# A change to a kernel

A Trainium2 kernel in raw Bass. Each change is traced through the code before it is run; then its result is given, and at the end why.

## The inputs

From the reference program:

~~~python
D_MODEL = 1024
BATCH = 1
SEQ = 512
DEPTH = 2
SSD_D_INNER = D_MODEL
SSD_HEADDIM = 64
SSD_HEADS = SSD_D_INNER // SSD_HEADDIM
SSD_GROUPS = 2
SSD_STATE = 128
SSD_CONV = 5
SSD_CHUNK = 128
MLSTM_D = D_MODEL
MLSTM_HEADS = 8
MLSTM_HEADDIM = MLSTM_D // MLSTM_HEADS
MLSTM_CHUNK = 128
GLA_HEADS = 4
GLA_DK = D_MODEL // 2
GLA_DV = D_MODEL
GLA_HEAD_DK = GLA_DK // GLA_HEADS
GLA_HEAD_DV = GLA_DV // GLA_HEADS
GLA_RANK = 16
GLA_TAU = 16.0
GLA_CHUNK = 64
FFN_DIM = 11 * D_MODEL // 4
FFN_CONV = 3
NORM_EPS = 1e-6
SSD_XBC = SSD_D_INNER + 2 * SSD_GROUPS * SSD_STATE
L0_SPLITS = (SSD_D_INNER, SSD_XBC, 2 * SSD_HEADS, MLSTM_D, MLSTM_D, MLSTM_D, MLSTM_D, 4 * MLSTM_HEADS)
L0_IN = sum(L0_SPLITS)
L0_MIX = SSD_D_INNER + MLSTM_D
L1_SPLITS = (GLA_DK, GLA_DK, GLA_DV, GLA_DV, 2 * GLA_RANK)
L1_IN = sum(L1_SPLITS)
N_EVEN_LAYERS = (DEPTH + 1) // 2
N_ODD_LAYERS = DEPTH // 2
DEPTH_2 = 1
N_HEADS_A = 8
N_KV_HEADS_A = 2
HEAD_DIM_A = 64
IDX_HEADS = 8
IDX_DIM = 64
def setup_inputs(seed=0):
    out = dict(first_inputs(seed))
    for name, value in second_inputs(seed + 1).items():
        if name != "x":
            out[name + "_2"] = value
    return out
def setup_inputs(seed=0):
    import zlib
    import numpy as np
    out = dict(_drawn_inputs(seed))
    spreads = {}
    factors = {'ab_ig_bias': 4.478,
     'g_mix_2': 3.355,
     'b_gate_2': 8.0,
     'g_qa_2': 7.997,
     'g_ka_2': 8.0,
     'g_idx_k_2': 6.44,
     'conv_b_2': 21.535,
     'ln_g_2': 13.498,
     'ln_b_2': 35.763,
     'g_mem_2': 8.0,
     'g_qm_2': 8.0,
     'g_km_2': 8.0,
     'b_rg_2': 64.0,
     'b_re_2': 54.226,
     'g_ffn_2': 5.93}
    for name, (base, spread) in spreads.items():
        noise = np.random.default_rng([zlib.crc32(name.encode()), seed]).standard_normal(out[name].shape)
        drawn = base * np.exp(spread * noise) if base else spread * noise
        out[name] = jnp.asarray(drawn.astype(out[name].dtype))
    for name, factor in factors.items():
        out[name] = (out[name] * factor).astype(out[name].dtype)
    return out
~~~

## The kernel

This version passes the check below. Parts that the changes do not touch are left out, as marked.

~~~python
from contextlib import ExitStack
import numpy as np
import concourse.bass as bass
from concourse import mybir
F32 = mybir.dt.float32
F32R = mybir.dt.float32r
U32 = mybir.dt.uint32
I32 = mybir.dt.int32
ALU = mybir.AluOpType
ACT = mybir.ActivationFunctionType
AX = mybir.AxisListType
P = 128
T = 512
NT = T // P
D = 1024
KD = D // P
BANK = 512
# ... lines 18 to 33 left out
GLA_H, GLA_DK, GLA_DV, GLA_RANK, GLA_TAU, GLA_L = 4, 128, 256, 16, 16.0, 64
# ... lines 35 to 44 left out
NE, EPG, NG, EF = 32, 8, 4, 256
# ... lines 46 to 57 left out
        self.sem, self.base = sem, 0
# ... lines 59 to 72 left out
    k.nc, k.A = nc, A
    seen = {}
    def sb(name, shape, dt=F32, to=ctx):
        seen[name] = seen.get(name, 0) + 1
        name = name if seen[name] == 1 else f"{name}_{seen[name]}"
        return to.enter_context(nc.sbuf_tensor(name, shape, dt))
    def signal(name):
        return Signal(ctx.enter_context(nc.semaphore(name)))
    k.new_count = signal
    k.ps = ctx.enter_context(nc.psum_tensor("ps", [P, NBANKS, BANK], F32))
# ... lines 83 to 85 left out
    k.ident = sb("ident", [P, P])
# ... lines 87 to 95 left out
    k.up_loaded = [signal("up_loaded0"), signal("up_loaded1")]
# ... lines 97 to 108 left out
    k.x_ready = signal("x_ready")
    k.w_hi_ready, k.w_lo_ready, k.h_hi_ready, k.h_lo_ready, k.products = (
        signal(name) for name in ("w_hi_ready", "w_lo_ready", "h_hi_ready", "h_lo_ready", "products"))
# ... lines 112 to 120 left out
    k.sb = signal("step_sb")
# ... lines 122 to 124 left out
def load_weights(k, sp, w, width=None):
    s = sum(k.asked) % 2
    tiles, cols = w.shape[0] // P, w.shape[1]
# ... lines 128 to 136 left out
def setup(k, first, xn, extra, extra_loaded):
    nc, A = k.nc, k.A
    rows = k.h[:, :, :].rearrange("p a b -> p (a b)")[:, 0:7 * P].rearrange("p (g c) -> p g c", g=7)
# ... lines 140 to 224 left out
def norm_rows(k, dve, src, xn, tiles, loaded=None):
# ... lines 226 to 242 left out
def norm_to_cm(k, src, gain, dst, xn, tiles=NT, rows_done=False, loaded=None):
# ... lines 244 to 278 left out
def rest(engine, lo, whole, hi):
    return engine.tensor_tensor(lo, whole, hi.bitcast(F32), ALU.subtract)
def product(nc, out, left, right, start, stop, **more):
    nc.tensor.matmul(out, left[0], right[0], start=start, stop=False, **more)
    nc.tensor.matmul(out, left[0], right[1], start=False, stop=False, **more)
    return nc.tensor.matmul(out, left[1], right[0], start=False, stop=stop, **more)
PIECES = 3
PER_CM = KD // 2
def project(k, jobs, src=None, tiles=NT, after=(), cold=False, vector=None, scalar=None, load=None, split=True, depth=PIECES, held=None, fresh=True, fill=0):
# ... lines 288 to 295 left out
    for j, (w, layout, _) in enumerate(jobs):
        first, cols = len(accs), w.shape[1]
# ... lines 298 to 334 left out
    def part(buffer, p):
        j, rows, cols = pieces[p]
        t, n = rows.stop - rows.start, cols.stop - cols.start
        return buffer[:, p % depth, 0:t * n].rearrange("p (t n) -> p t n", t=t)
    with ExitStack() as own:
# ... lines 340 to 357 left out
        def _(pe):
            fill_wait(k, NBANKS - 1, 2)
            ready, turned = 0, 0 if fresh else KD
            for j, n, rows, p in groups:
# ... lines 362 to 370 left out
                for c in rows:
# ... lines 372 to 379 left out
                    if c >= turned:
                        turned = c + 1
# ... lines 382 to 449 left out
def project_out(k, lhs, tiles, w, gain, next_gain, after=(), scratch=None, x_back=None):
# ... lines 451 to 474 left out
    with ExitStack() as own:
# ... lines 476 to 494 left out
        def _(pe):
            def tile(n, t):
                for half in range(2):
                    last = product(nc, k.ps[:, 2 * t + half, :], [h[:, n % ROWS_HELD, t * P:(t + 1) * P] for h in (l_hi, l_lo)],
                                   [h[:, n % ROWS_HELD, half * BANK:(half + 1) * BANK] for h in (w_hi, w_lo)], n == 0, n == tiles - 1,
                                   skip_group_check=True)
# ... lines 501 to 509 left out
            def turned(t):
# ... lines 511 to 527 left out
        def _(act):
# ... lines 529 to 539 left out
            def result(t):
                if gain is not None:
                    act.wait_ge(*k.products(bulk + t + 1))
                    root_of(t, whole(t), ss, root, k.root_ready)
# ... lines 544 to 551 left out
        def _(dve):
# ... lines 553 to 560 left out
            def result(t):
                if gain is None:
                    dve.wait_ge(*k.products(bulk + t + 1))
                    nc.vector.tensor_tensor(k.x[:, t, :], k.x[:, t, :], whole(t), ALU.add).then_inc(k.x_ready.sem, 1)
                    return
                dve.wait_ge(*k.root_ready(t + 1))
                nc.vector.reciprocal(ss[:, t:t + 1], root[:, t:t + 1])
                dve.drain()
                nc.vector.scalar_tensor_tensor(out=scratch[:, t, :], in0=whole(t), scalar=ss[:, t:t + 1], in1=k.gpost[:, :],
                                               op0=ALU.mult, op1=ALU.mult)
                dve.drain()
                nc.vector.tensor_tensor(k.x[:, t, :], k.x[:, t, :], scratch[:, t, :], ALU.add).then_inc(k.x_ready.sem, 1)
# ... lines 573 to 584 left out
    for signal in (k.w_hi_ready, k.w_lo_ready, k.h_hi_ready, k.h_lo_ready):
        signal.close(tiles)
    k.products.close(bulk + NT)
    for signal in (k.x_ready, k.mean_ready, k.turned_read):
        signal.close(NT)
    for signal in (k.norm_ready, k.acc_ready):
# ... lines 591 to 684 left out
class Stream:
# ... lines 686 to 689 left out
        self.after, self.done = [], []
# ... lines 691 to 731 left out
    def rest(self, dve, p):
        k = self.k
        dve.wait_ge(*k.w_hi_ready(p + 1))
        rest(k.nc.vector, self.part(1, p), self.raw(p), self.part(0, p)).then_inc(k.w_lo_ready.sem, 1)
# ... lines 736 to 781 left out
def front(k, g, keep, b):
# ... lines 783 to 836 left out
    with nc.Block(no_gpsimd_drain=True) as block:
# ... lines 838 to 863 left out
        def _(pe):
# ... lines 865 to 895 left out
            def scores():
                pe.wait_ge(*conv_ready(XT))
                pe.wait_ge(*x_read(4))
                for grp in range(2):
                    for c in range(NT):
                        last = nc.tensor.matmul(k.ps[:, 6 + grp, chunk(c)], b.bc[:, grp, chunk(c)], b.bc[:, 2 + grp, chunk(c)], start=True, stop=True,
                                                skip_group_check=True)
# ... lines 903 to 922 left out
            def mixed(n):
# ... lines 924 to 930 left out
                for j in range(4):
                    at = slice((hg * 4 + j) * SSD_P, (hg * 4 + j + 1) * SSD_P)
                    last = nc.tensor.matmul(k.ps[:, 6, at], b.wt[:, n % 2, chunk(j)], b.xdt[:, 2 * grp + d, at], start=(n % 4 == 0 and j == 0), stop=(n % 4 == 3),
                                            skip_group_check=True)
                last.then_inc(y_done.sem, 1)
            def carried(q, which):
# ... lines 937 to 939 left out
                before = sum(len(ways(m // 2)) for m in range(q)) + which
# ... lines 941 to 1072 left out
        def _(dve):
# ... lines 1074 to 1194 left out
            def carried(q, which):
# ... lines 1196 to 1198 left out
                before = sum(len(ways(m // 2)) for m in range(q)) + which
# ... lines 1200 to 1229 left out
            rest(nc.vector, b.dtg_w[1][:, :, :], b.dtg_raw[:, :, :], b.dtg_w[0][:, :, :]).then_inc(dtg_lo.sem, 1)
# ... lines 1231 to 1294 left out
def mlstm_gates(k, g, r):
# ... lines 1296 to 1302 left out
    with nc.Block(no_gpsimd_drain=True) as block:
# ... lines 1304 to 1337 left out
        def _(dve):
# ... lines 1339 to 1371 left out
            nc.vector.tensor_tensor(r.diag[:, :].rearrange("h (n q) -> h n q", n=H), spread(so[:, :, :, :].rearrange("h s d c -> h (s d c)").rearrange("h (o q) -> h o q", o=1), [H, H, 4 * NT]),
                                    spread(k.ident[0:H, 0:H].rearrange("h (n o) -> h n o", o=1), [H, H, 4 * NT]), ALU.mult).then_inc(k.vc.sem, 1)
# ... lines 1374 to 1399 left out
def mlstm_states(k, r, k_cm, v, cst, kw, o, o_dram):
# ... lines 1401 to 1409 left out
    with nc.Block(no_gpsimd_drain=True) as block:
# ... lines 1411 to 1440 left out
        def _(act):
            act.wait_ge(*k.da(1))
            nc.scalar.copy(r.nm_rows[0:H, :, :], r.nm[:, :, :]).then_inc(k.sa.sem, 1)
            act.wait_ge(*k.da(2))
            nc.scalar.copy(r.si_rows[0:H, :, :], r.si[:, :, :]).then_inc(k.sa.sem, 1)
# ... lines 1446 to 1497 left out
def mlstm_mix(k, g, r, q_cm, k_cm, v, cst, hm, o, sq, ms, b, first_out):
# ... lines 1499 to 1501 left out
    NUM, S, SI, ARG = 0, 3, (4, 7), 5
# ... lines 1503 to 1509 left out
    with nc.Block(no_gpsimd_drain=True) as block:
# ... lines 1511 to 1514 left out
        def _(pe):
# ... lines 1516 to 1521 left out
            def rows(n):
# ... lines 1523 to 1678 left out
    nc, A, sb = k.nc, k.A, k.alloc
# ... lines 1680 to 1779 left out
def load_up(k, sp, w, s, at):
    wt = w.rearrange("(t p) n -> p t n", p=P)
    for half in range(2):
        sp.dma_start(up_slot(k, s)[:, :, half, :], wt[:, :, bass.ds(at + half * FFN, P)]).then_inc(k.up_loaded[s].sem, 16)
# ... lines 1784 to 1790 left out
def ffn(k, layer, gain, next_gain, after):
# ... lines 1792 to 1812 left out
    def wait(engine, signal, i, per, more):
        sem, base = signal(0)
        engine.wait_ge(sem, i * per + (base + more))
# ... lines 1816 to 1820 left out
    def down_parts(n):
        at = [0, 4 * D, 7 * D, 10 * D, 13 * D][n % ROWS_HELD]
        rows, left = area[:, at:at + 2 * D], area[:, at + 2 * D:at + 3 * D]
# ... lines 1824 to 1835 left out
    with ExitStack() as own:
# ... lines 1837 to 1860 left out
        def _(pe):
# ... lines 1862 to 1872 left out
            def tile(n, t):
                rows, left = down_parts(n)
# ... lines 1875 to 1878 left out
            def turned(t):
# ... lines 1880 to 1918 left out
        def _(act):
            def split(i, s):
                wait(act, k.up_loaded[s], i, 32, 32)
                for half in range(2):
                    nc.scalar.copy(up_part(0, s, half), up_slot(k, s)[:, :, half, :]).then_inc(k.w_hi_ready.sem, 1)
# ... lines 1924 to 1935 left out
            def split_down(n):
                if n % 4 == 0:
                    act.wait_ge(k.loaded[landed[n // 4][0]].sem, landed[n // 4][1])
                act.wait_ge(*k.products(FT - 1 if n == 0 else FT if n < ROWS_HELD else FT + n - ROWS_HELD + 1))
                act.wait_ge(*k.vb(2 + n + 1))
                rows, left = down_parts(n)
                nc.scalar.copy(rows[0], down_raw(n)).then_inc(k.w_hi_ready.sem, 1)
                nc.scalar.copy(left[0], g_cm[:, n, :]).then_inc(k.h_hi_ready.sem, 1)
# ... lines 1944 to 1947 left out
            def result(t):
                act.wait_ge(*k.products(FT + bulk + t + 1))
                root_of(t, whole(t), ss, root, k.root_ready)
            def norm(t):
                act.wait_ge(*k.x_ready(t + 1))
                root_of(t, k.x[:, t, :], ss2, root2, k.mean_ready)
            def read_out(t):
                act.wait_ge(*k.acc_ready(2 * t + 1))
                nc.scalar.copy(*turned_half(t, 0)).then_inc(k.turned_read.sem, 1)
            split(0, 0)
            for c in range(KD):
                nc.scalar.copy(h_hi[:, c, :], k.h[:, c, :]).then_inc(k.h_hi_ready.sem, 1)
# ... lines 1960 to 1969 left out
        def _(dve):
            def remainders(i, s):
                for half in range(2):
                    wait(dve, k.w_hi_ready, i, 4, 2 * s + half + 1)
                    rest(nc.vector, up_part(1, s, half), up_slot(k, s)[:, :, half, :], up_part(0, s, half)).then_inc(k.w_lo_ready.sem, 1)
            def down_remainders(n):
                rows, left = down_parts(n)
                dve.wait_ge(*k.w_hi_ready(2 * FT + n + 1))
                rest(nc.vector, rows[1], down_raw(n), rows[0]).then_inc(k.w_lo_ready.sem, 1)
                dve.wait_ge(*k.h_hi_ready(KD + n + 1))
                rest(nc.vector, left[1], g_cm[:, n, :], left[0]).then_inc(k.h_lo_ready.sem, 1)
# ... lines 1981 to 2000 left out
            def result(t):
                dve.wait_ge(*k.root_ready(t + 1))
                nc.vector.reciprocal(ss[:, t:t + 1], root[:, t:t + 1])
                dve.drain()
                nc.vector.scalar_tensor_tensor(out=scratch[:, t, :], in0=whole(t), scalar=ss[:, t:t + 1], in1=k.gpost[:, :],
                                               op0=ALU.mult, op1=ALU.mult)
                dve.drain()
                nc.vector.tensor_tensor(k.x[:, t, :], k.x[:, t, :], scratch[:, t, :], ALU.add).then_inc(k.x_ready.sem, 1)
# ... lines 2009 to 2021 left out
            for c in range(KD):
                dve.wait_ge(*k.h_hi_ready(c + 1))
                rest(nc.vector, h_lo[:, c, :], k.h[:, c, :], h_hi[:, c, :]).then_inc(k.h_lo_ready.sem, 1)
# ... lines 2025 to 2034 left out
    for signal in (k.sa, k.sb, k.va):
# ... lines 2036 to 2043 left out
    for signal in (k.root_ready, k.x_ready, k.mean_ready, k.turned_read):
        signal.close(NT)
    for signal in (k.norm_ready, k.acc_ready):
# ... lines 2047 to 2062 left out
def gla_stream(k, jobs, b):
    nc = k.nc
    H, W = GLA_H, GLA_DV
    S = 1.0 / GLA_TAU
# ... lines 2067 to 2097 left out
    with nc.Block(no_gpsimd_drain=True) as block:
# ... lines 2099 to 2134 left out
        def _(pe):
# ... lines 2136 to 2145 left out
            def decay(i):
# ... lines 2147 to 2152 left out
                rows = slice(32 * d, 32 * d + GLA_RANK)
                nc.tensor.matmul(k.ps[:, 4 + i % 2, :], b.w2[rows, h * P:(h + 1) * P], b.glr[rows, :], start=True, stop=True).then_inc(decayed.sem, 1)
            def turn(u):
# ... lines 2156 to 2163 left out
                last.then_inc(turned.sem, 1)
            def scores(h):
# ... lines 2166 to 2170 left out
                for d in range(2):
                    for t in range(NT):
                        last = nc.tensor.matmul(k.ps[:, 4 + d, tok(t)], b.kd[:, tile(d, h), tok(t)], b.q_in[:, tile(d, h), tok(t)], start=True, stop=True,
                                                skip_group_check=True)
                    last.then_inc(scored.sem, 1)
            def states(g):
# ... lines 2177 to 2180 left out
                for h, d, c, _ in moves(g):
                    rows = slice((c % 2) * GLA_L, (c % 2 + 1) * GLA_L)
# ... lines 2183 to 2247 left out
        def _(act):
            def evacuate(a):
# ... lines 2250 to 2253 left out
                if j < 2:
                    nc.scalar.copy(b.v[:, t, j * BANK:(j + 1) * BANK], st.bank(a)).then_inc(k.acc_free.sem, 1)
                else:
                    nc.scalar.activation(b.r[:, a - 16, :], st.bank(a), ACT.Silu).then_inc(k.acc_free.sem, 1)
# ... lines 2258 to 2267 left out
            nc.scalar.copy(b.glr_w[0], k.glr_raw[:, :, :]).then_inc(glr_hi.sem, 1)
            for c in range(KD):
                nc.scalar.copy(b.h_hi[:, c, :], k.h[:, c, :]).then_inc(k.h_hi_ready.sem, 1)
                if c in (2, 5):
                    st.cast(act, c // 3, 1)
            for p in range(NP + 1):
                if p + LA < NP:
                    st.cast(act, p + LA, 1)
                if p == 0:
                    act.wait_ge(*k.products(1))
                    nc.scalar.copy(b.glr[:, :], k.ps[0:GLR_W, 7, :]).then_inc(glr_ready.sem, 1)
# ... lines 2279 to 2307 left out
                if p in TURNS:
                    u = TURNS[p]
                    d, h = order[u]
                    act.wait_ge(*turned(u + 1))
                    nc.scalar.copy(b.kw[:, u, :], k.ps[:, 4 + u % 2, :]).then_inc(kwt_ready.sem, 1)
# ... lines 2313 to 2320 left out
        def _(dve):
# ... lines 2322 to 2387 left out
            rest(nc.vector, b.glr_w[1], k.glr_raw[:, :, :], b.glr_w[0]).then_inc(glr_lo.sem, 1)
            for c in range(KD):
                dve.wait_ge(*k.h_hi_ready(c + 1))
                rest(nc.vector, b.h_lo[:, c, :], k.h[:, c, :], b.h_hi[:, c, :]).then_inc(k.h_lo_ready.sem, 1)
# ... lines 2392 to 2438 left out
    nc, A, sb = k.nc, k.A, k.alloc
# ... lines 2440 to 2470 left out
def attends(k, causal, memory, s, pt):
    nc = k.nc
    A, M = causal, memory
# ... lines 2474 to 2477 left out
    first = {(kind.heads, t): min(n for n, u in enumerate(units) if u[0] is kind and u[1] == t) for kind in (A, M) for t in range(NT)}
# ... lines 2479 to 2481 left out
    A.at, M.at = 0, NT * A.heads
    A.bank, M.bank = lambda t: AV + t % 2, lambda t: MV
# ... lines 2484 to 2491 left out
    with nc.Block(no_gpsimd_drain=True) as block:
        @block.tensor
        def _(pe):
# ... lines 2495 to 2499 left out
            def turned(n):
# ... lines 2501 to 2572 left out
        def _(act):
            def out(n):
                kind, t, h = units[n]
                if kind is A:
# ... lines 2577 to 2579 left out
                    nc.scalar.copy(pt[:, n % 2, 0:kind.keys_of(t)], k.ps[:, TB + n % 2, 0:kind.keys_of(t)]).then_inc(k.sb.sem, 1)
# ... lines 2581 to 2626 left out
    half = HD // 2
# ... lines 2628 to 2673 left out
def turn_heads(k, rot, cm, index, padded, km, km_cm):
    nc = k.nc
    alone = [(PAIR_K + 2 * g + side, NQ + g, side) for g in range(NKV) for side in range(2)] + [(INDEX + PAIR_KI + side, QK_HEADS + NIDX, side) for side in range(2)]
    def turned(c):
# ... lines 2678 to 2680 left out
    tiles = PAIRS + MH
    with nc.Block(no_gpsimd_drain=True) as block:
# ... lines 2683 to 2688 left out
        def _(dve):
# ... lines 2690 to 2692 left out
            for c in range(1, tiles, 2):
                dve.wait_ge(*k.pa(c + 1))
                nc.vector.tensor_copy(*turned(c)).then_inc(k.vb.sem, 1)
# ... lines 2696 to 2718 left out
        def _(act):
            for c in range(0, tiles, 2):
                act.wait_ge(*k.pa(c + 1))
                nc.scalar.copy(*turned(c)).then_inc(k.sa.sem, 1)
# ... lines 2723 to 2773 left out
    tiles = range(1, NT)
    for step in range(TOPK // 8):
# ... lines 2776 to 2852 left out
def merge(k, branches, weights, gates, tmp, after, held):
# ... lines 2854 to 2868 left out
    with ExitStack() as own:
# ... lines 2870 to 2905 left out
        def _(dve):
            def remainders(p):
# ... lines 2908 to 2910 left out
                rest(nc.vector, w_lo[:, p % PIECES, :], raw(p), w_hi[:, p % PIECES, :]).then_inc(k.w_lo_ready.sem, 1)
# ... lines 2912 to 2933 left out
        def _(act):
            for p, (b, c) in enumerate(pieces):
# ... lines 2936 to 2940 left out
                nc.scalar.copy(w_hi[:, p % PIECES, :], raw(p)).then_inc(k.w_hi_ready.sem, 1)
# ... lines 2942 to 2958 left out
def mixers2(k, next_gain, after):
    nc, A, sb = k.nc, k.A, k.alloc
# ... lines 2961 to 2966 left out
    with ExitStack() as c:
# ... lines 2968 to 3059 left out
        turned = scratch[:, 0:NT, :]
# ... lines 3061 to 3083 left out
def route(k, wr, r, rows, rows_dram, prefetch):
# ... lines 3085 to 3089 left out
    with nc.Block(no_gpsimd_drain=True) as block:
        @block.sync
        def _(sp):
            sp.dma_start(rows_dram.rearrange("(t p) d -> p t d", p=P), rows).then_inc(k.param_loaded.sem, 16)
# ... lines 3094 to 3103 left out
        def _(pe):
            pe.wait_ge(*k.weights_loaded(32))
            for t in range(NT):
                for c in range(KD):
                    last = nc.tensor.matmul(k.ps[:, 0, t * n:(t + 1) * n], k.h[:, c, t * P:(t + 1) * P], wr[:, c, :], start=(c == 0), stop=(c == KD - 1),
                                            skip_group_check=True)
            last.then_inc(k.pa.sem, 1)
        @block.vector
        def _(dve):
            def first(out, values, top, w, fall):
# ... lines 3114 to 3165 left out
            nc.scalar.activation(ex[:, :, 0:NG], ex[:, :, 0:NG], ACT.Exp).then_inc(k.sa.sem, 1)
            act.wait_ge(*k.va(2))
            nc.scalar.activation(m2[:, :, :], m2[:, :, :], ACT.Exp).then_inc(k.sa.sem, 1)
    k.ga.close(1)
    k.pa.close(1)
    k.va.close(2)
    k.sa.close(2)
    k.param_loaded.close(16)
    k.weights_loaded.close(32)
SLOTS = 2 * T
ROWS = 96
# ... lines 3177 to 3182 stand in the diff
        @block.sync
        def _(sp):
            sp.wait_ge(*k.sa(1))
            sp.dma_start(y_dram[NE * ROWS:, :].rearrange("(s p) d -> p s d", p=ROWS),
                         zeros[0:ROWS, :].rearrange("p (o d) -> p o d", o=1).to_broadcast([ROWS, NB - NE, D])).then_inc(y_zeroed, 16)
        @block.tensor
        def _(pe):
            ps = k.ps[:, 0, :]
            for t in range(NT):
                for before in range(t):
                    nc.tensor.matmul(ps[:, t * NE:(t + 1) * NE], k.ones[:, :], r.both[:, before, :], start=(before == 0), stop=False, skip_group_check=True)
                nc.tensor.matmul(ps[:, t * NE:(t + 1) * NE], k.tri[0][:, :], r.both[:, t, :], start=(t == 0), stop=True, skip_group_check=True)
            for t in range(NT):
                nc.tensor.matmul(ps[:, NT * NE:(NT + 1) * NE], k.ones[:, :], r.both[:, t, :], start=(t == 0), stop=(t == NT - 1), skip_group_check=True)
            nc.tensor.matmul(ps[:, (NT + 1) * NE:(NT + 1) * NE + 1], k.tri[0][:, :], k.ones[:, 0:1], start=True, stop=True,
                             skip_group_check=True).then_inc(k.pa.sem, 1)
            pe.wait_ge(*k.va(1))
            for n in range(2 * NT):
                last = nc.tensor.matmul(k.ps[0:ROWS, 1, 0:NB], r.is_slot[:, n, :], r.is_block[:, n, :], start=(n == 0), stop=(n == 2 * NT - 1))
            last.then_inc(k.pb.sem, 1)
        @block.vector
        def _(dve):
            nc.vector.memset(zeros[:, :], 0.0).then_inc(k.sa.sem, 1)
# ... lines 3206 to 3270 left out
            nc.vector.tensor_scalar(r.before_last[:, :], r.count[:, :], -1.0, None, ALU.add)
            nc.vector.tensor_scalar(r.expert[:, :], r.expert_f[:, :, 0], float(NE - 1), None, ALU.min)
            dve.wait_ge(*k.pb(1))
            nc.vector.tensor_copy(r.token[0:ROWS, :], k.ps[0:ROWS, 1, 0:NB])
    k.pa.close(1)
    k.va.close(1)
    k.pb.close(1)
    k.sa.close(1)
def at_block(n, times=1, more=0):
    if isinstance(n, tuple):
        return n[0] * (2 * times) + (n[1] * times + more)
# ... lines 3282 to 3296 stand in the diff
        step(0)
        step(1)
        with engine.Fori(1, NB // 2 - 1) as i:
            with engine.If(i <= before):
                step((i, 0, NB))
                step((i, 1, NB))
        step((before, 2, 4))
        step((before, 3, 4))
    def later(n, d):
# ... lines 3306 to 3311 stand in the diff
            def expert_of(n):
# ... lines 3313 to 3320 stand in the diff
                return isinstance(n, tuple) and n[1] >= 2 and n[2] == 4
            def store(n):
                sp.wait_ge(e.y_ready, at_block(n, 1, 1))
# ... lines 3324 to 3342 stand in the diff
        def _(pool):
            def step(n):
                s = side(n)
                if not early(n, 2):
                    pool.wait_ge(e.turned, at_block(n, 1, -1))
                nc.gpsimd.tensor_copy(e.slot_token[0:ROWS, s:s + 1], r.token[0:ROWS, bass.ds(at_block(n), 1)] if isinstance(n, tuple) else r.token[0:ROWS, n:n + 1])
                pool.drain()
                nc.gpsimd.indirect_dma_start(e.rows[0:ROWS, s, :], None, rows_dram, bass.IndirectOffsetOnAxis(ap=e.slot_token[0:ROWS, s:s + 1], axis=0))\
                    .then_inc(e.gathered[s], 16)
            each_block(pool, pair_before_last(nc.gpsimd), step)
            pool.drain()
        @block.tensor
        def _(pe):
            def turn_rows(n):
                s = side(n)
                pe.wait_ge(e.gathered[s], pair(n, 16))
# ... lines 3359 to 3377 stand in the diff
                pe.wait_ge(e.hid_split, at_block(n, 1, 1))
                if not early(n, 1):
                    pe.wait_ge(e.y_ready, at_block(n))
                for half in range(2):
                    for j in range(FTE):
                        last = product(nc, k.ps[0:ROWS, YB + half, :], [h[:, s, j * ROWS:(j + 1) * ROWS] for h in (e.hid_hi, e.hid_lo)],
                                       [w[:, s, j, half * BANK:(half + 1) * BANK] for w in (e.dn_hi, e.dn_lo)], j == 0, j == FTE - 1)
                last.then_inc(e.down_done, 1)
            def step(n):
                if inside(n, 1):
                    first(later(n, 1))
# ... lines 3389 to 3407 stand in the diff
                if not early(n, 2):
# ... lines 3409 to 3479 stand in the diff
    tiles = out.rearrange("o (t p) d -> p (o t) d", p=P)
    with nc.Block(no_gpsimd_drain=True) as block:
        @block.gpsimd
        def _(pool):
            for n in range(2 * NT):
                at = (n % 2) * NT + n // 2
                nc.gpsimd.indirect_dma_start(picked[:, n, :], None, y_dram, bass.IndirectOffsetOnAxis(ap=r.row[:, at:at + 1], axis=0))\
                    .then_inc(r.row_picked[n], 16)
            for n in range(2 * NT):
                pool.wait_ge(r.row_picked[n], 16)
            pool.drain()
# ... lines 3491 to 3513 left out
def moe(k, out):
    nc, A, sb = k.nc, k.A, k.alloc
    with ExitStack() as c:
# ... lines 3517 to 3519 left out
        r.lg, r.ex, r.oneg, r.m1, r.m2, r.one1, r.one2, r.tmp, r.both = (
            sb("moe_" + name, [P, NT, w], to=c) for name, w in (("logits", NG + NE), ("ex", NG), ("group", NG), ("share1", 1), ("share2", 1),
                                                                ("one1", NE), ("one2", NE), ("tmp", 2), ("both", NE)))
# ... lines 3523 to 3525 left out
        r.blocks, r.end, r.start = (sb("moe_" + name, [P, NE], to=c) for name in ("blocks", "block_end", "block_start"))
# ... lines 3527 to 3530 left out
        r.total = sb("moe_total", [P, 1], to=c)
        r.row = sb("moe_row", [P, 2 * NT], I32, to=c)
        r.token_id = sb("moe_token_id", [P, NT], to=c)
        r.is_slot = sb("moe_is_slot", [P, 2 * NT, ROWS], to=c)
        r.is_block = sb("moe_is_block", [P, 2 * NT, NB], to=c)
        r.ended = sb("moe_ended", [P, NB, NE], to=c)
        r.expert_f = sb("moe_expert_f", [P, NB, 1], to=c)
        r.expert = sb("moe_expert", [P, NB], I32, to=c)
        r.pairs = sb("moe_pairs", [P, NB // 2], to=c)
        r.count = sb("moe_count", [P, 1], to=c)
        r.before_last = sb("moe_before_last", [P, 1], I32, to=c)
# ... lines 3542 to 3562 stand in the diff
        rows_dram = nc.dram_tensor("normalised_rows", (T, D), F32, kind="Internal").ap()
# ... lines 3564 to 3570 stand in the diff
        experts(k, r, rows_dram, y_dram, up, dn, e)
        picked = k.ring[:, :, :].rearrange("p s n -> p (s n)").rearrange("p (n d) -> p n d", n=2 * NT)
        combine(k, r, y_dram, picked, out)
def build(nc, A, out):
    with ExitStack() as ctx:
        k = open_kernel(nc, ctx, A)
        k.ytmp = k.alloc("y_tmp", [P, NT, D])
        with ExitStack() as early:
            k.glr_raw = k.alloc("gate_rows_w", [P, KD, GLR_W], to=early)
            layer0(k, A["norm_g"][0, 2], [ffn_first(k, 0)])
# ... lines 3581 to 3586 left out
    half = HD // 2
# ... lines 3588 to 3604 left out
~~~

## The check

Each version is built for the chip and then run in the instruction-level simulator with its race detector on. The run must end, and the outputs must be finite and agree with the reference within bounds. A version can fail by a data race, a semaphore race, a deadlock, NaN or inf, wrong values, a read of memory that it has not written, or a refusal by the build. The simulator fills memory that was never written with NaN and refuses most reads of bytes that still belong to an earlier tile.

## Change 1, to the kernel above

~~~diff
--- before.py
+++ after.py
@@ -3177,6 +3177,12 @@
 MOST = -(-T // ROWS)
 NB = 2 * -(-(NE + SLOTS // ROWS) // 2)
 FTE = EF // P
+WHOLE = 2
+SPLITS = (KD - WHOLE) // 2
+SPLIT_ROWS, WHOLE_ROWS = slice(0, SPLITS), slice(SPLITS, KD // 2)
+X_SPLIT = ((0, NT), (NT, KD - WHOLE))
+def up_rows(w):
+    return w.rearrange("e (t p b) n -> e p t (b n)", p=P, b=2)
 def place(k, r, zeros, y_dram, y_zeroed):
     nc = k.nc
     with nc.Block(no_gpsimd_drain=True) as block:
@@ -3282,15 +3288,17 @@
     return n * times + more
 def experts(k, r, rows_dram, y_dram, up, dn, e):
     nc, A = k.nc, k.A
-    wu = A["w_up_2"][0].rearrange("e (t p) n -> e p t n", p=P)
+    wu = up_rows(A["w_up_2"][0])
     wd = A["w_down_2"][0].rearrange("e (t p) n -> e p t n", p=P)
-    XB, UB, YB = 0, 2, 4
+    XB, UB, YB, HB = 0, 2, 4, 6
     def side(n):
         return n[1] % 2 if isinstance(n, tuple) else n % 2
     def early(n, before):
         return not isinstance(n, tuple) and n < before
     def pair(n, per):
         return n[0] * per + (n[1] // 2 + 1) * per if isinstance(n, tuple) else (n // 2 + 1) * per
+    def pairs_before(n):
+        return n[0] * 16 + 16 * (n[1] // 2) if isinstance(n, tuple) else 16 * (n // 2)
     def pair_before_last(queue):
         return queue.value_load(r.before_last[0:1, 0:1], min_val=0, max_val=NB // 2 - 2)
     def each_block(engine, before, step):
@@ -3306,6 +3314,13 @@
         return (n[0], n[1] + d, n[2]) if isinstance(n, tuple) else n + d
     def inside(n, d):
         return n[1] + d < n[2] if isinstance(n, tuple) else n + d >= 0
+    def up_runs(ap):
+        return ap.rearrange("p (t b) n -> p t (b n)", b=2)
+    def turned_x(first, last):
+        half = first // NT
+        return k.ps[:, XB + half, (first % NT) * ROWS:(last - half * NT) * ROWS].rearrange("p (c m) -> p c m", m=ROWS)
+    def turned_hidden():
+        return k.ps[:, HB, 0:FTE * ROWS]
     with nc.Block(no_gpsimd_drain=True) as block:
         @block.sync
         def _(sp):
@@ -3313,8 +3328,8 @@
                 at = at_block(n)
                 one = r.expert[0:1, bass.ds(at, 1)] if isinstance(n, tuple) else r.expert[0:1, at:at + 1]
                 return nc.sync.value_load(one, min_val=0, max_val=NE - 1)
-            def load_up(n, expert):
-                sp.dma_start(up[side(n)], wu[bass.ds(expert, 1)].rearrange("o p t n -> p (o t) n")).then_inc(e.up_loaded[side(n)], 16)
+            def load_up(n, expert, tiles, signal):
+                sp.dma_start(up_runs(up[side(n)])[:, tiles, :], wu[bass.ds(expert, 1)].rearrange("o p t n -> p (o t) n")[:, tiles, :]).then_inc(signal[side(n)], 16)
             def load_down(n, expert):
                 sp.dma_start(dn[side(n)], wd[bass.ds(expert, 1)].rearrange("o p t n -> p (o t) n")).then_inc(e.down_loaded[side(n)], 16)
             def of_last_pair(n):
@@ -3324,19 +3339,22 @@
                 sp.dma_start(y_dram[bass.ds(at_block(n, ROWS), ROWS), :] if isinstance(n, tuple) else y_dram[n * ROWS:(n + 1) * ROWS, :],
                              e.y[0:ROWS, side(n), :]).then_inc(e.y_ended if of_last_pair(n) else e.y_stored[side(n)], 16)
             def step(n):
-                if inside(n, -1) and inside(n, 1):
-                    expert = expert_of(later(n, 1))
-                    sp.wait_ge(e.down_split, at_block(n))
-                    load_down(later(n, 1), expert)
-                if inside(n, 2):
+                more = inside(n, 2)
+                if more:
                     expert = expert_of(later(n, 2))
-                    sp.wait_ge(e.up_done, at_block(n, 1, 1))
-                    load_up(later(n, 2), expert)
-                if inside(n, -1):
-                    store(later(n, -1))
+                    sp.wait_ge(e.up_split, at_block(n, SPLITS, SPLITS))
+                    load_up(later(n, 2), expert, SPLIT_ROWS, e.up_loaded)
+                if inside(n, -2):
+                    store(later(n, -2))
+                if more:
+                    sp.wait_ge(e.whole_done, at_block(n, 1, 1))
+                    load_up(later(n, 2), expert, WHOLE_ROWS, e.whole_loaded)
+                    sp.wait_ge(e.down_split, at_block(n, 1, 1))
+                    load_down(later(n, 2), expert)
             before = pair_before_last(nc.sync)
             sp.wait_ge(e.y_zeroed, 16)
             each_block(sp, before, step)
+            store((before, 2, 4))
             store((before, 3, 4))
             sp.wait_ge(e.y_ended, 32)
         @block.gpsimd
@@ -3359,19 +3377,32 @@
                 if not early(n, 1):
                     pe.wait_ge(e.x_ready, at_block(n))
                 for c in range(KD):
-                    last = nc.tensor.transpose(k.ps[:, XB + c // NT, (c % NT) * ROWS:(c % NT + 1) * ROWS], e.rows[0:ROWS, s, c * P:(c + 1) * P], k.ident[0:ROWS, 0:ROWS])
+                    features = e.rows[0:ROWS, s, (c // 2) * 2 * P:(c // 2 + 1) * 2 * P].rearrange("r (p b) -> r b p", b=2)[:, c % 2, :]
+                    last = nc.tensor.transpose(k.ps[:, XB + c // NT, (c % NT) * ROWS:(c % NT + 1) * ROWS], features, k.ident[0:ROWS, 0:ROWS])
                 last.then_inc(e.turned, 1)
             def first(n):
                 s = side(n)
+                out = k.ps[0:ROWS, UB + s, :]
                 pe.wait_ge(e.x_ready, at_block(n, 1, 1))
-                pe.wait_ge(e.up_loaded[s], pair(n, 16))
+                pe.wait_ge(e.whole_loaded[s], pair(n, 16))
                 if not early(n, 2):
                     pe.wait_ge(e.hidden, at_block(n, 1, -1))
-                for m in range(2 * FTE):
-                    for c in range(KD):
-                        last = nc.tensor.matmul(k.ps[:, UB + s, m * ROWS:(m + 1) * ROWS], up[s][:, c, m * P:(m + 1) * P], e.x[:, s, c, :],
-                                                start=(c == 0), stop=(c == KD - 1), skip_group_check=True)
-                last.then_inc(e.up_done, 1)
+                for c in range(WHOLE):
+                    last = nc.tensor.matmul(out, e.x_whole[:, s, c, :], up[s][:, KD - WHOLE + c, :], start=(c == 0), stop=False)
+                last.then_inc(e.whole_done, 1)
+                for q in range(SPLITS):
+                    pe.wait_ge(e.up_split, at_block(n, SPLITS, q + 1))
+                    for c in (2 * q, 2 * q + 1):
+                        last = product(nc, out, [x[:, s, c, :] for x in (e.x_hi, e.x_lo)], [w[:, c, :] for w in (e.up_hi, e.up_lo)], False, c == 2 * SPLITS - 1)
+                    last.then_inc(e.up_done, 1)
+            def turn_hidden(n):
+                s = side(n)
+                pe.wait_ge(e.hidden, at_block(n, 1, 1))
+                if not early(n, 1):
+                    pe.wait_ge(e.hid_split, at_block(n))
+                for j in range(FTE):
+                    last = nc.tensor.transpose(turned_hidden()[:, j * ROWS:(j + 1) * ROWS], e.hid[0:ROWS, s, j * P:(j + 1) * P], k.ident[0:ROWS, 0:ROWS])
+                last.then_inc(e.hid_turned, 1)
             def second(n):
                 s = side(n)
                 pe.wait_ge(e.down_split, at_block(n, 1, 1))
@@ -3389,19 +3420,43 @@
                 if inside(n, 2):
                     turn_rows(later(n, 2))
                 second(n)
+                if inside(n, 1):
+                    turn_hidden(later(n, 1))
             fill_wait(k, NBANKS - 1, 3)
             turn_rows(0)
             first(0)
             turn_rows(1)
+            turn_hidden(0)
             each_block(pe, pair_before_last(nc.tensor), step)
         @block.scalar
         def _(act):
+            def split_up(n, q):
+                s = side(n)
+                if q == 0:
+                    act.wait_ge(e.up_loaded[s], pair(n, 16))
+                if not early(n, 1):
+                    act.wait_ge(e.up_done, at_block(n, SPLITS, q + 1 - SPLITS))
+                nc.scalar.copy(e.up_hi[:, 2 * q:2 * q + 2, :], up[s][:, 2 * q:2 * q + 2, :]).then_inc(e.up_cast, 1)
+            def split_x(n):
+                s = side(n)
+                act.wait_ge(e.turned, at_block(n, 1, 1))
+                if not early(n, 2):
+                    act.wait_ge(e.up_done, at_block(n, SPLITS, -SPLITS))
+                for first, end in X_SPLIT:
+                    last = nc.scalar.copy(e.x_hi[:, s, first:end, :], turned_x(first, end))
+                last.then_inc(e.x_cast, 1)
             def silu(n):
                 s = side(n)
-                act.wait_ge(e.up_done, at_block(n, 1, 1))
+                act.wait_ge(e.up_done, at_block(n, SPLITS, SPLITS))
                 if not early(n, 2):
                     act.wait_ge(e.hidden, at_block(n, 1, -1))
-                nc.scalar.activation(e.silu[:, s, :], k.ps[:, UB + s, 0:FTE * ROWS], ACT.Silu).then_inc(e.silu_ready, 1)
+                nc.scalar.activation(e.silu[0:ROWS, s, :], k.ps[0:ROWS, UB + s, 0:EF], ACT.Silu).then_inc(e.silu_ready, 1)
+            def split_hidden(n):
+                s = side(n)
+                act.wait_ge(e.hid_turned, at_block(n, 1, 1))
+                if not early(n, 2):
+                    act.wait_ge(e.down_done, at_block(n, 1, -1))
+                nc.scalar.copy(e.hid_hi[:, s, :], turned_hidden()).then_inc(e.hid_cast, 1)
             def split_down(n):
                 s = side(n)
                 act.wait_ge(e.down_loaded[s], pair(n, 16))
@@ -3409,71 +3464,94 @@
                     act.wait_ge(e.down_done, at_block(n, 1, -1))
                 for j in range(FTE):
                     nc.scalar.copy(e.dn_hi[:, s, j, :], dn[s][:, j, :]).then_inc(e.down_cast, 1)
-            def split_hidden(n):
+            def result(n):
                 s = side(n)
-                act.wait_ge(e.hidden, at_block(n, 1, 1))
-                if not early(n, 2):
-                    act.wait_ge(e.down_done, at_block(n, 1, -1))
-                nc.scalar.copy(e.hid_hi[:, s, :], e.hid[:, s, :]).then_inc(e.hid_cast, 1)
-            def step(n):
-                s = side(n)
-                if inside(n, 1):
-                    silu(later(n, 1))
-                    split_hidden(later(n, 1))
                 act.wait_ge(e.down_done, at_block(n, 1, 1))
                 if not early(n, 2):
-                    act.wait_ge(e.y_stored[s], at_block_pairs(n))
+                    act.wait_ge(e.y_stored[s], pairs_before(n))
                 for half in range(2):
                     last = nc.scalar.copy(e.y[0:ROWS, s, half * BANK:(half + 1) * BANK], k.ps[0:ROWS, YB + half, :])
                 last.then_inc(e.y_ready, 1)
+            def step(n):
                 if inside(n, 1):
                     split_down(later(n, 1))
-            def at_block_pairs(n):
-                return n[0] * 16 + 16 * (n[1] // 2) if isinstance(n, tuple) else 16 * (n // 2)
+                if inside(n, 2):
+                    split_up(later(n, 2), 0)
+                    split_up(later(n, 2), 1)
+                if inside(n, 1):
+                    silu(later(n, 1))
+                if inside(n, 2):
+                    split_x(later(n, 2))
+                    split_up(later(n, 2), 2)
+                result(n)
+                if inside(n, 1):
+                    split_hidden(later(n, 1))
+            for q in range(SPLITS):
+                split_up(0, q)
+            split_x(0)
             split_down(0)
+            split_up(1, 0)
+            split_up(1, 1)
             silu(0)
+            split_x(1)
+            split_up(1, 2)
             split_hidden(0)
             each_block(act, pair_before_last(nc.scalar), step)
         @block.vector
         def _(dve):
+            def split_up(n, q):
+                s = side(n)
+                dve.wait_ge(e.up_cast, at_block(n, SPLITS, q + 1))
+                rest(nc.vector, e.up_lo[:, 2 * q:2 * q + 2, :], up[s][:, 2 * q:2 * q + 2, :], e.up_hi[:, 2 * q:2 * q + 2, :]).then_inc(e.up_split, 1)
             def columns(n):
                 s = side(n)
                 dve.wait_ge(e.turned, at_block(n, 1, 1))
                 if not early(n, 2):
-                    dve.wait_ge(e.up_done, at_block(n, 1, -1))
-                for half in range(2):
-                    c = slice(half * NT, (half + 1) * NT)
-                    last = nc.vector.tensor_copy(e.x[:, s, c, :], k.ps[:, XB + half, 0:NT * ROWS].rearrange("p (c m) -> p c m", c=NT))
+                    dve.wait_ge(e.up_done, at_block(n, SPLITS, -SPLITS))
+                nc.vector.tensor_copy(e.x_whole[:, s, :, :], turned_x(KD - WHOLE, KD))
+                dve.wait_ge(e.x_cast, at_block(n, 1, 1))
+                for first, end in X_SPLIT:
+                    last = rest(nc.vector, e.x_lo[:, s, first:end, :], turned_x(first, end), e.x_hi[:, s, first:end, :])
                 last.then_inc(e.x_ready, 1)
             def gated(n):
                 s = side(n)
                 dve.wait_ge(e.silu_ready, at_block(n, 1, 1))
                 if not early(n, 2):
-                    dve.wait_ge(e.hid_split, at_block(n, 1, -1))
-                nc.vector.tensor_tensor(e.hid[:, s, :], e.silu[:, s, :], k.ps[:, UB + s, FTE * ROWS:2 * FTE * ROWS], ALU.mult).then_inc(e.hidden, 1)
-            def split(n):
+                    dve.wait_ge(e.hid_turned, at_block(n, 1, -1))
+                nc.vector.tensor_tensor(e.hid[0:ROWS, s, :], e.silu[0:ROWS, s, :], k.ps[0:ROWS, UB + s, EF:2 * EF], ALU.mult).then_inc(e.hidden, 1)
+            def split_hidden(n):
+                s = side(n)
+                dve.wait_ge(e.hid_cast, at_block(n, 1, 1))
+                rest(nc.vector, e.hid_lo[:, s, :], turned_hidden(), e.hid_hi[:, s, :]).then_inc(e.hid_split, 1)
+            def split_down(n):
                 s = side(n)
                 for j in range(FTE):
                     dve.wait_ge(e.down_cast, at_block(n, FTE, j + 1))
                     last = rest(nc.vector, e.dn_lo[:, s, j, :], dn[s][:, j, :], e.dn_hi[:, s, j, :])
                 last.then_inc(e.down_split, 1)
-            def split_hidden(n):
-                s = side(n)
-                dve.wait_ge(e.hid_cast, at_block(n, 1, 1))
-                rest(nc.vector, e.hid_lo[:, s, :], e.hid[:, s, :], e.hid_hi[:, s, :]).then_inc(e.hid_split, 1)
             def step(n):
                 if inside(n, 1):
+                    split_down(later(n, 1))
+                if inside(n, 2):
+                    split_up(later(n, 2), 0)
+                    split_up(later(n, 2), 1)
+                if inside(n, 1):
                     gated(later(n, 1))
-                    split_hidden(later(n, 1))
                 if inside(n, 2):
                     columns(later(n, 2))
+                    split_up(later(n, 2), 2)
                 if inside(n, 1):
-                    split(later(n, 1))
+                    split_hidden(later(n, 1))
+            for q in range(SPLITS):
+                split_up(0, q)
             columns(0)
-            split(0)
+            split_down(0)
+            split_up(1, 0)
+            split_up(1, 1)
             gated(0)
+            columns(1)
+            split_up(1, 2)
             split_hidden(0)
-            columns(1)
             each_block(dve, pair_before_last(nc.vector), step)
 def combine(k, r, y_dram, picked, out):
     nc = k.nc
@@ -3542,21 +3620,24 @@
         r.token = sb("moe_token", [P, NB], I32, to=c)
         r.row_picked = [k.new_count(f"row_picked{n}").sem for n in range(2 * NT)]
         e = Kernel()
-        e.rows = sb("expert_rows", [P, 2, D], to=c)
-        e.x = sb("expert_x", [P, 2, KD, ROWS], to=c)
-        e.silu = sb("expert_silu", [P, 2, FTE * ROWS], to=c)
-        e.hid = sb("expert_hid", [P, 2, FTE * ROWS], to=c)
+        e.rows, e.y = (k.ytmp[:, 2 * n:2 * n + 2, :] for n in range(2))
+        e.x_hi, e.x_lo = (sb("expert_x_" + name, [P, 2, KD - WHOLE, ROWS], F32R, c) for name in ("hi", "lo"))
+        e.x_whole = sb("expert_x_whole", [P, 2, WHOLE, ROWS], to=c)
+        e.up_hi, e.up_lo = (sb("expert_up_" + name, [P, KD - WHOLE, BANK], F32R, c) for name in ("hi", "lo"))
+        flat_h = k.h[:, :, :].rearrange("p c t -> p (c t)")
+        e.silu, e.hid = (flat_h[:, n * 2 * EF:(n + 1) * 2 * EF].rearrange("p (s f) -> p s f", s=2) for n in range(2))
         e.dn_hi, e.dn_lo = (sb("expert_down_" + name, [P, 2, FTE, D], F32R, c) for name in ("hi", "lo"))
         e.hid_hi, e.hid_lo = (sb("expert_hid_" + name, [P, 2, FTE * ROWS], F32R, c) for name in ("hi", "lo"))
-        e.zeros = sb("zeros", [P, D], to=c)
-        e.y = sb("expert_y", [P, 2, D], to=c)
+        e.zeros = flat_h[:, 4 * EF:4 * EF + D]
         e.slot_token = sb("expert_slot_token", [P, 2], I32, to=c)
-        e.up_loaded, e.down_loaded, e.gathered, e.y_stored = (
-            [k.new_count(f"{name}{s}").sem for s in range(2)] for name in ("expert_up_loaded", "expert_down_loaded", "rows_gathered", "y_stored"))
+        e.up_loaded, e.whole_loaded, e.down_loaded, e.gathered, e.y_stored = (
+            [k.new_count(f"{name}{s}").sem for s in range(2)] for name in ("expert_up_loaded", "expert_whole_loaded", "expert_down_loaded", "rows_gathered", "y_stored"))
         e.y_zeroed, e.y_ended = (k.new_count(name).sem for name in ("y_zeroed", "y_ended"))
-        e.turned, e.x_ready, e.up_done, e.silu_ready, e.hidden, e.down_cast, e.down_split, e.hid_cast, e.hid_split, e.down_done, e.y_ready = (
-            k.new_count(name).sem for name in ("rows_turned", "columns_ready", "up_done", "silu_ready", "hidden_ready", "down_cast", "down_split", "hidden_cast",
-                                               "hidden_split", "down_done", "y_ready"))
+        e.turned, e.x_cast, e.x_ready, e.up_cast, e.up_split, e.whole_done, e.up_done, e.silu_ready, e.hidden, e.hid_turned = (
+            k.new_count(name).sem for name in ("rows_turned", "columns_cast", "columns_ready", "up_cast", "up_split", "whole_done", "up_done", "silu_ready",
+                                               "hidden_ready", "hidden_turned"))
+        e.down_cast, e.down_split, e.hid_cast, e.hid_split, e.down_done, e.y_ready = (
+            k.new_count(name).sem for name in ("down_cast", "down_split", "hidden_cast", "hidden_split", "down_done", "y_ready"))
         down = sb("moe_down", [P, 2, FTE, D], to=c)
         up = [k.ring[:, s, :].rearrange("p (t n) -> p t n", t=KD) for s in range(2)]
         dn = [down[:, s, :, :] for s in range(2)]
@@ -3564,7 +3645,8 @@
         y_dram = nc.dram_tensor("expert_results", (NB * ROWS, D), F32, kind="Internal").ap()
         def first_experts(sp):
             for n in range(2):
-                sp.dma_start(up[n], A["w_up_2"][0][n].rearrange("(t p) n -> p t n", p=P)).then_inc(e.up_loaded[n], 16)
+                for tiles, signal in ((SPLIT_ROWS, e.up_loaded), (WHOLE_ROWS, e.whole_loaded)):
+                    sp.dma_start(up[n].rearrange("p (t b) n -> p t (b n)", b=2)[:, tiles, :], up_rows(A["w_up_2"][0])[n][:, tiles, :]).then_inc(signal[n], 16)
                 sp.dma_start(dn[n], A["w_down_2"][0][n].rearrange("(t p) n -> p t n", p=P)).then_inc(e.down_loaded[n], 16)
         route(k, wr, r, k.ytmp[:, :, :], rows_dram, first_experts)
         place(k, r, e.zeros, y_dram, e.y_zeroed)
~~~

### Trace

1. Hunks in order.
   - Constants: WHOLE=2, SPLITS=(8-2)//2=3, X_SPLIT=((0,4),(4,6)), and `up_rows`, a new row order for the weights.
   - `experts` helpers: HB=6, `pairs_before`, `up_runs`, `turned_x` (banks 0 and 1), `turned_hidden` (bank 6).
   - SP: split and whole loads on `up_loaded` and `whole_loaded`; the store moves to two steps later.
   - PE: strided transposes; `first` is one 96x512 group in bank 2+s; `turn_hidden` is new.
   - ACT: `split_up`, `split_x`, and row-major `silu`.
   - DVE: `split_up`, `columns` with `x_whole` and `x_lo`, `split_hidden` from PSUM.
   - `moe`: rows and y alias `k.ytmp`; silu, hid and zeros alias `k.h`; new tiles and semaphores; the prefetch is split in two.

2. Layout. `"e (t p b) n -> e p t (b n)"` puts weight row 256t+2p+b in tile c=2t+b. The transpose takes `(c // 2) * 2 * P` onward with `"r (p b) -> r b p"` at `c % 2`, which is feature 256(c//2)+2p+c%2. Both operands agree. SPLIT_ROWS 0:3 covers c=0..5 and WHOLE_ROWS 3:4 covers c=6,7.

3. `turned_x`: (0,4) gives bank 0 columns 0:384; (4,6) gives bank 1 columns 0:192; (6,8) gives bank 1 columns 192:384. The shapes are 4, 2 and 2 tiles of 96, matching their destinations.

4. Accumulation. `start=(c == 0)` on the whole tiles opens the group in bank 2+s, the products use start False, and stop comes at c=5. 512 fp32 fill exactly one bank. The bank's next opening waits `hidden` >= n-1, so `gated(n-2)`, and `silu(n-2)` before it, have read it.

5. Can `up_hi`, which has one buffer for both sides, be overwritten early? `split_up(n,q)` waits `up_done` at 3n+q-2. For n=1, q=0 that is 1, which is block 0's q=0 product; for n=4, q=2 it is 12, which is block 3's last. DVE's `up_lo` write follows `up_cast`, which comes after that wait, so both halves are protected.

6. Loads. SP's split load for n+2 waits `up_split` 3n+3, which covers the ACT and DVE reads of tiles 0..5. The whole load waits `whole_done` n+1, after PE's reads of tiles 6,7. The down load waits `down_split` n+1. The next load on each semaphore is issued only after the previous count was consumed, so increments do not mix.

7. Stores. Steps 0 and 1 store nothing, since `inside(n, -2)` is false. (1,0,NB) stores (1,-2), block 0 at row 0. The last steps store (before,0,4) and (before,1,4) on `y_stored`, then two stores go to `y_ended`, reaching 32. With before=0 these are blocks 0,1 then 2,3. `result(n)` waits 16*(n//2), so block n-2's store has landed.

8. Does anything wait in a cycle?
   - Prelude: ACT casts block 0 and x 0; DVE makes x_ready 1; PE runs `first(0)`, raising up_done to 3; ACT's `split_up(1,0)` then proceeds. `turn_rows(1)` needs x_ready 1, and `turn_hidden(0)` needs hidden 1.
   - Step n: `first(n+1)` uses up_split values from step n-1. ACT's `split_x(n+2)` needs turned n+3, issued by PE before `second(n)`. ACT's `split_hidden(n+1)` comes after `result(n)`, as PE's `turn_hidden(n+1)` comes after `second(n)`.
   - SP's split load for n+2 precedes store n-2, whose y_ready is old.
   - The last step skips the n+1 work on every queue. No cycle appears.

9. Hidden path. Hid reuse waits `hid_turned` n-1, bank 6 reuse waits `hid_split` n, and hid_hi waits `down_done` n-1. DVE reads bank 6 only after `hid_cast`, so that bank has one reader at a time.

10. Aliases. silu covers h columns 0:512, hid 512:1024, zeros 1024:2048, all inside 4096 and disjoint. Route's PE reads of `k.h` end in `last.then_inc(k.pa.sem, 1)`; the DVE lines consuming it are left out. `k.ytmp` is the source of the rows store; the line waiting for that store is left out, and the gather needs that store through `rows_dram` in any case. Growth is 35328-29696=5632 bytes per partition; the total cannot be formed.

11. Operand rules. `rest(... turned_x ...)` has one PSUM input on DVE and hi in SBUF. Casts to F32R come from ACT, and PE writes only PSUM. Pool touches only SBUF and DRAM.

12. Banks 0 and 1: do ACT and DVE read one bank together? ACT's `split_x` waits `e.turned` and `e.up_done`, then copies bank 0 and then bank 1 columns 0:192, incrementing `x_cast` only at the end. DVE's `columns` waits the same two semaphores and issues `nc.vector.tensor_copy(e.x_whole[:, s, :, :], turned_x(KD - WHOLE, KD))`, on bank 1 columns 192:384, before `dve.wait_ge(e.x_cast, at_block(n, 1, 1))`. Nothing orders that copy with ACT's second copy. The removed code had DVE alone reading these banks.

13. Is different columns enough, or reads only? The Trainium skill's page "PSUM — Partial Sum Buffer" states that ScalarE and VectorE reads of one bank and quadrant at the same time collide, reads against reads included, even at disjoint columns, and return wrong data. Both copies span all four quadrants.

14. Can timing meet? In a steady step ACT runs `silu(n+1)`, then `split_x(n+2)`. DVE runs `gated(n+1)`, released by `silu_ready`, then `columns(n+2)`. While ACT copies 384 columns of bank 0, DVE multiplies 256 columns out of bank 2 or 3; then both turn to bank 1. By the VectorE page's costs, PSUM reads take (172+384)/1.2=463 ns on ACT and (120+256)/0.96=392 ns on DVE. If `turned` is already up, the following bank 1 copies of 303 and 325 ns largely coincide.

15. Weighing. Data flow, counts and buffer reuse close. What stays open is the unordered ACT and DVE access to bank 1, recurring in the prelude's block 1 and every later block. The forecast is a PSUM bank conflict reported as a race. The doubt is whether the detector counts two reads; if it does not, the version should pass.

Verdict before the run: it fails with a data race (chance of passing: 47 in 100).

### Result

The version failed with a data race.

~~~text
PsumBankConflict: PSUM bank conflict (core 0): Activation READ(ps) and the earlier DVE READ(ps) both use PSUM bank 1, partitions 0-31, and nothing orders them: the earlier instruction is DVE instruction #2007 and engine Activation is only synchronized with DVE instructions through #2003.
Prior Instruction I-17000 : DVE TensorCopy wait:S[rows_turned]>=1 out=[dt.float32@expert_x_whole_set:[[384, 128], [1, 192]]] in=[dt.float32@ps_set+704:[[4096, 128], [1, 192]]] 
Current Instruction I-16790 : ACT TensorCopy out=[dt.float32r@expert_x_hi_set+384:[[1152, 128], [1, 192]]] in=[dt.float32@ps_set+512:[[4096, 128], [1, 192]]]  update:S[columns_cast]++1
~~~

## Trying a fix

Step 12 found this fault. In the message the earlier read is DVE's `x_whole` copy (`ps_set+704`, 192 columns, block 0) and the current one ACT's second `x_hi` copy (`ps_set+512`), both in bank 1. A repair can order the two; waiting for `x_cast` before DVE's copy does so.

~~~diff
--- before.py
+++ after.py
@@ -3509,6 +3509,6 @@
                 if not early(n, 2):
                     dve.wait_ge(e.up_done, at_block(n, SPLITS, -SPLITS))
+                dve.wait_ge(e.x_cast, at_block(n, 1, 1))
                 nc.vector.tensor_copy(e.x_whole[:, s, :, :], turned_x(KD - WHOLE, KD))
-                dve.wait_ge(e.x_cast, at_block(n, 1, 1))
                 for first, end in X_SPLIT:
                     last = rest(nc.vector, e.x_lo[:, s, first:end, :], turned_x(first, end), e.x_hi[:, s, first:end, :])
~~~

`x_cast` rises with ACT's last copy of the block, so every DVE read of banks 0 and 1 now follows ACT's reads. ACT's next `split_x` waits `turned`, which PE raises only after `x_ready`, so the reverse order holds too. No count or space changes, and `split_x` needs nothing of the same block's `columns`, so no cycle arises. Banks 2, 3 and 6 are already handed over by `silu_ready` and `hid_cast`. A hidden second fault, or values out of bounds, remains possible. Chance of passing: 85 in 100.

The patched version passed the check.

The run confirms that with DVE's copy behind `x_cast` the build, the race check and the values pass; the patched version was not run on a chip. The patch cures the fault: the two reads of bank 1 are now ordered. It gives up a harmless overlap, since `x_cast` rises only after both of ACT's copies, so DVE's bank 1 copy can no longer run beside ACT's bank 0 copy. The printed code shows no other place to mend.

## Why change 1 failed

The rule that decides the case comes from the Trainium skill's page "PSUM — Partial Sum Buffer": ScalarE and VectorE may not be in one bank and quadrant at the same time, reads against reads and disjoint columns included.

Before the change DVE alone read banks 0 and 1 in the block of `experts`, and `turned` and `x_ready` ordered it with PE's writes.

A chip would be harmed whenever the two copies out of bank 1 overlap: the page reports `PSUM_COLLISION` and wrong data for colliding reads. How often they overlap here was not run.

The trace in hindsight. Step 12 decided it, and step 13 supplied the read-against-read rule.

Step 15 puts the conflict in "the prelude's block 1 and every later block", which leaves out block 0, the block that the message names. Step 12's "waits the same two semaphores" likewise fails for blocks 0 and 1, where `early(n, 2)` leaves only `turned`.

The failing run settles step 15's doubt whether two reads count. The check of the patched version reported no fault in the lines that step 10 could not see.

To carry over. When a change gives a second engine access to a PSUM bank, check that semaphores, directly or through other engines, order every pair of accesses by different engines to one bank and quadrant, even two reads of disjoint columns. Check the first blocks too, where start-up exceptions drop waits.
